# A change to a kernel

A Trainium2 kernel in raw Bass. Each change is traced through the code before it is run; then its result is given, and at the end why.

## The inputs

From the reference program:

~~~python
D_MODEL = 1024
BATCH = 1
SEQ = 512
DEPTH = 1
HEAD_DIM = 64
MIX_WIDTH = D_MODEL
FOX_WIDTH = MIX_WIDTH // 2
NSA_WIDTH = MIX_WIDTH - FOX_WIDTH
FOX_HEADS = FOX_WIDTH // HEAD_DIM
NSA_HEADS = NSA_WIDTH // HEAD_DIM
NSA_KV_HEADS = 2
NSA_GROUP = NSA_HEADS // NSA_KV_HEADS
NSA_KV_WIDTH = NSA_KV_HEADS * HEAD_DIM
Q_BLOCK = 128
CMP_BLOCK = 32
CMP_STRIDE = 16
CMP_HIDDEN = 2 * HEAD_DIM
SLC_BLOCK = 64
N_SELECT = 16
WINDOW = 512
ROPE_THETA = 10000.0
RMS_EPS = 1e-6
SLC_RATIO = SLC_BLOCK // CMP_STRIDE
CMP_PAD_LEFT = CMP_BLOCK // CMP_STRIDE - 1
N_OVERLAP = (SLC_BLOCK + CMP_BLOCK) // CMP_STRIDE - 1
IN_SPLITS = (FOX_WIDTH, FOX_WIDTH, FOX_WIDTH, FOX_HEADS, FOX_WIDTH,
             NSA_WIDTH, NSA_KV_WIDTH, NSA_KV_WIDTH, NSA_KV_WIDTH, NSA_KV_WIDTH,
             NSA_KV_WIDTH, NSA_KV_WIDTH, 3 * NSA_HEADS, NSA_WIDTH)
IN_WIDTH = 4 * FOX_WIDTH + FOX_HEADS + 2 * NSA_WIDTH + 6 * NSA_KV_WIDTH + 3 * NSA_HEADS
kernel_name = 'hybrid_fox_nsa_block'
def setup_inputs(seed: int = 0) -> dict:
    key = jax.random.key(seed)
    ks = jax.random.split(key, 16)
    f32 = jnp.float32
    def nrm(k, shape, fan_in):
        return jax.random.normal(k, shape, f32) * (fan_in ** -0.5)
    flat = CMP_BLOCK * HEAD_DIM
    return {
        'x': jax.random.normal(ks[0], (BATCH, SEQ, D_MODEL), f32),
        'c': jax.random.normal(ks[1], (BATCH, D_MODEL), f32),
        'g_pre': 1.0 + 0.05 * jax.random.normal(ks[2], (DEPTH, D_MODEL), f32),
        'g_post': 1.0 + 0.05 * jax.random.normal(ks[3], (DEPTH, D_MODEL), f32),
        'w_ada': nrm(ks[4], (DEPTH, D_MODEL, 3 * D_MODEL), D_MODEL),
        'b_ada': 0.01 * jax.random.normal(ks[5], (DEPTH, 3 * D_MODEL), f32),
        'w_in': nrm(ks[6], (DEPTH, D_MODEL, IN_WIDTH), D_MODEL),
        'b_forget': jax.random.uniform(ks[7], (DEPTH, FOX_HEADS), f32, 3.0, 6.0),
        'w_cmp_k1': nrm(ks[8], (DEPTH, flat, CMP_HIDDEN), flat),
        'w_cmp_k2': nrm(ks[9], (DEPTH, CMP_HIDDEN, HEAD_DIM), CMP_HIDDEN),
        'w_cmp_v1': nrm(ks[10], (DEPTH, flat, CMP_HIDDEN), flat),
        'w_cmp_v2': nrm(ks[11], (DEPTH, CMP_HIDDEN, HEAD_DIM), CMP_HIDDEN),
        'pe_cmp_k': 0.1 * jax.random.normal(ks[12], (DEPTH, CMP_BLOCK, HEAD_DIM), f32),
        'pe_cmp_v': 0.1 * jax.random.normal(ks[13], (DEPTH, CMP_BLOCK, HEAD_DIM), f32),
        'w_out': nrm(ks[14], (DEPTH, MIX_WIDTH, D_MODEL), MIX_WIDTH),
    }
def setup_inputs(seed=0):
    import zlib
    import numpy as np
    out = dict(_drawn_inputs(seed))
    spreads = {}
    factors = {'b_ada': 4.216, 'pe_cmp_k': 8.0, 'pe_cmp_v': 3.267}
    for name, (base, spread) in spreads.items():
        noise = np.random.default_rng([zlib.crc32(name.encode()), seed]).standard_normal(out[name].shape)
        drawn = base * np.exp(spread * noise) if base else spread * noise
        out[name] = jnp.asarray(drawn.astype(out[name].dtype))
    for name, factor in factors.items():
        out[name] = (out[name] * factor).astype(out[name].dtype)
    return out
~~~

## The kernel

This version passes the check below. Parts that the changes do not touch are left out, as marked.

~~~python
from contextlib import ExitStack
import concourse.bass as bass
from concourse import mybir
F32 = mybir.dt.float32
R32 = mybir.dt.float32r
ALU = mybir.AluOpType
ACT = mybir.ActivationFunctionType
AX_X = mybir.AxisListType.X
P = 128
SEQ = 512
DM = 1024
HD = 64
NT = SEQ // P
KD = DM // P
FOX_W = DM // 2
FOX_H = FOX_W // HD
NSA_H = FOX_H
KV_W = 2 * HD
CMP_BLOCK, CMP_STRIDE = 32, 16
NCMP = (SEQ - CMP_BLOCK) // CMP_STRIDE + 1
NC = NCMP + 1
KC = CMP_BLOCK * HD // P
EPS = 1e-6
NEG = -1.0e30
QSCALE = HD ** -0.5
C_FQ, C_FK, C_FV, C_FF = 0, FOX_W, 2 * FOX_W, 3 * FOX_W
C_FZ = C_FF + FOX_H
C_NQ = C_FZ + FOX_W
C_KC = C_NQ + FOX_W
C_VC, C_KS, C_VS, C_KW, C_VW = (C_KC + i * KV_W for i in range(1, 6))
C_NG = C_KC + 6 * KV_W
C_NZ = C_NG + 3 * NSA_H
R_C, R_GPRE, R_ADA, R_GPOST, R_PEK, R_PEV, R_END = 0, 8, 16, 40, 48, 64, 80
K_ID, K_MASK, K_CMASK, K_SEL, K_END = 0, 128, 256, 256 + NT * NC, 256 + NT * NC + 8
PROLOGUE = [("vecsT", 0)] + [("ada", n) for n in range(16)] + [("xT", d) for d in range(KD)] + [
    ("vsw", 0), ("vsw", 1), ("ffng", 0), ("kc", 0), ("ffT", 0),
    ("fv", 0), ("fv", 1), ("fv", 2), ("fv", 3), ("fq", 0), ("fk", 0)]
FILL = [
    [("fq", 1), ("fk", 1)], [("fz", 0), ("vc", 0)], [("fq", 2), ("fk", 2)], [("fz", 1), ("hidk", 0)],
    [("fq", 3), ("fk", 3)], [("fz", 2), ("kc2", 0), ("ks", 0)], [("nq", 0), ("hidv", 0)],
    [("fz", 3), ("kw", 0), ("vc2", 0)],
    [("Sc", 0)], [("PcT", 0), ("nq", 1)], [("nz", 0)], [("gate", 0)],
    [("Sc", 1), ("gate", 1)], [("PcT", 1), ("nq", 2)], [("nz", 1)], [("gate", 2)],
    [("Sc", 2), ("gate", 3)], [("PcT", 2), ("nq", 3)], [("nz", 2)], [("gate", 4)],
    [("Sc", 3), ("gate", 5)], [("PcT", 3), ("gate", 6)], [("nz", 3)], [("gate", 7)],
]
JOBS = PROLOGUE + [j for f in FILL for j in f]
JOB = {j: n for n, j in enumerate(JOBS)}
READERS = dict(vecsT="D", ada="D", xT="AD", vsw="AD", ffng="AD", kc="AD", ffT="D", fv="AD", fq="AD",
               fk="AD", fz="AD", vc="A", hidk="AD", hidv="AD", kc2="AD", vc2="AD", ks="AD", nq="AD",
               kw="AD", nz="AD", Sc="D", PcT="AD", gate="AD")
def emptied(who, n):
    return sum(who in READERS[k] for k, _ in JOBS[:n + 1])
NRAW, NSPLIT = 4, 4
def units_of(job):
    kind, i = job
    if kind == "vsw":
        return [("vs", 0), ("vw", 0)] if i == 0 else []
    if kind == "fv":
        return [("fv", i), ("fv", i + 1)] if i in (0, 2) else []
    if kind in ("hidk", "hidv"):
        return [(kind, 0), (kind, 1)]
    if kind in ("ada", "ffng", "kc", "fq", "fk", "fz", "vc", "ks", "nq", "kw", "nz", "gate"):
        return [job]
    return []
UNITS = [u for j in JOBS for u in units_of(j)] + [("wo", k) for k in range(KD)]
UNIT = {u: n for n, u in enumerate(UNITS)}
DIRECT = ("ada", "hidk", "hidv")
PREP = [u for u in UNITS if u[0] not in DIRECT]
SPLIT = [u for u in PREP if u[0] != "gate"]
SPLITN = {u: n for n, u in enumerate(SPLIT)}
TWO = ("ffng", "nq", "nz")
def dmas_of(u):
    return 2 if u[0] in TWO or (u[0] == "wo" and u[1] >= KD // 2) else 1
def landed(n):
    return 16 * sum(dmas_of(UNITS[m]) for m in range(n % NRAW, n + 1, NRAW))
JOB_OF = {u: JOB[j] for j in JOBS for u in units_of(j)}
# ... lines 78 to 80 left out
ROPED = [j for j in JOBS if j[0] in ("kc", "ks", "kw", "nq")]
ROPEN = {j: n for n, j in enumerate(ROPED)}
def rope_at(job):
    return SPLIT[SPLITN[job] + (1 if job == ("nq", 3) else 2)]
MIDJOB = [("hidk", 0), ("hidv", 0)]
def prep_after():
    out, nxt = {}, 0
    for n, j in enumerate(JOBS):
        out[j] = []
        if j[0] == "xT" and j[1] % 2 == 0 or n < JOB["xT", 0]:
            continue
        while nxt < len(PREP):
            u = PREP[nxt]
            if j[0] == "xT" and SPLITN[u] > j[1] // 2:
                break
            freed = [UNITS[r] for r in range(UNIT[u] - NRAW + 1)]
            if any(f[0] in DIRECT and JOB_OF[f] > n for f in freed):
                break
            if u[0] != "gate" and SPLITN[u] >= NSPLIT:
                before = SPLIT[SPLITN[u] - NSPLIT]
                if before[0] == "wo" or JOB_OF[before] > n:
                    break
            if u[0] == "gate" and u[1] >= 2 and JOB["gate", u[1] - 2] > n:
                break
            if u[0] == "gate" and any(PREP.index(rope_at(r)) < nxt and JOB[r] > n for r in ROPED):
                break
            out[j].append(u)
            nxt += 1
    return out, PREP[nxt:]
PREP_AFTER, PREP_LAST = prep_after()
INST = [(p, a, None) for p in range(4) for a in range(2)]
INST += [(4 + t, a, b) for t in range(4) for a in range(2) for b in range(2)]
NI = len(INST)
LAST_OF_PAIR = [max(s for s, i in enumerate(INST) if i[0] == p) for p in range(8)]
QT = [(3, 0, 0, 512), (2, 1, 0, 384), (0, 1, 384, 128), (1, 2, 0, 256)]
POFF = {q: g * 512 + c for q, g, c, _ in QT}
PTG = [[(0, 0)], [(1, 0), (3, 384)], [(2, 0)]]
PTW = [512, 512, 256]
def head_of(s):
    p, a, _ = INST[s]
    return 2 * p + a
def first_of_head(s):
    return INST[s][2] in (None, 0)
def last_of_head(s):
    return INST[s][2] in (None, 1)
def hybrid_layer_kernel(nc, x, c, g_pre, g_post, w_ada, b_ada, w_in, b_forget, w_cmp_k1, w_cmp_k2,
                        w_cmp_v1, w_cmp_v2, pe_cmp_k, pe_cmp_v, w_out, rope, consts, out):
    with ExitStack() as ctx:
        def sb(name, shape, dt=F32, scope=None):
            return (scope or ctx).enter_context(nc.sbuf_tensor(name, shape, dt))
        def sem(name):
            return ctx.enter_context(nc.semaphore(name))
        bank = [ctx.enter_context(nc.psum_tensor(f"bank{i}", [P, 512], F32)) for i in range(8)]
        S_BANK, PT_BANK, Y_BANK, PJ_BANK = bank[0:3], bank[3:5], bank[5], bank[6:8]
        hT_hi = sb("hT_hi", [P, KD, SEQ], R32)
        hT_lo = sb("hT_lo", [P, KD, SEQ], R32)
# ... lines 137 to 149 left out
        sz = sb("sz", [P, 2, SEQ])
# ... lines 151 to 184 left out
            qk_hi = sb("qk_hi", [P, 2, 2, SEQ], R32, mid)
            qk_lo = sb("qk_lo", [P, 2, 2, SEQ], R32, mid)
        with ExitStack() as late:
            x_res = sb("x_res", [P, NT, DM], F32, late)
        ctx.enter_context(nc.sbuf_tensor("hold", [P, NT, DM], F32))
# ... lines 190 to 195 left out
        y32 = sb("y32", [P, KD, SEQ])
        vf = sb("vf", [P, NT, FOX_H, 2, HD], R32)
        with ExitStack() as cmp:
            U = sb("U", [P, 2, SEQ], F32, cmp)
            B = sb("B", [P, KC, 2, NCMP], F32, cmp)
# ... lines 201 to 210 left out
        pj_ready, pj_act, pj_dve = sem("pj_ready"), sem("pj_act"), sem("pj_dve")
# ... lines 212 to 216 left out
        s_ready, max_done, exp_done, p_ready = (sem(n) for n in ("s_ready", "max_done", "exp_done", "p_ready"))
        pt_ready, pt_hi_done, pt_lo_done, pv_done = (sem(n) for n in ("pt_ready", "pt_hi_done", "pt_lo_done", "pv_done"))
        y_ready, ybot_done, y_done, y_final = (sem(n) for n in ("y_ready", "ybot_done", "y_done", "y_final"))
        c_shift, c_exp, c_prob = sem("c_shift"), sem("c_exp"), sem("c_prob")
        yh_done, yl_done = sem("yh_done"), sem("yl_done")
# ... lines 222 to 227 left out
        def _(sp):
# ... lines 229 to 232 left out
            def pieces(kind, i, dst):
# ... lines 234 to 245 left out
                    return [(dst[:, :, 0:HD], w_in_k[:, :, c0:c0 + HD]),
                            (dst[:, :, HD:P], w_in_k[:, :, c0 + 4 * HD:c0 + 5 * HD])]
                if kind == "wo":
                    if i < KD // 2:
                        return [(dst.rearrange("p k n -> p (k n)"), w_out[i * P:(i + 1) * P, :])]
                    r0 = FOX_W + (i - KD // 2) * HD
                    return [(dst[0:HD].rearrange("p k n -> p (k n)"), w_out[r0:r0 + HD, :]),
                            (dst[HD:P].rearrange("p k n -> p (k n)"), w_out[r0 + 4 * HD:r0 + 5 * HD, :])]
                c0 = first_col[kind] if kind in first_col else tile_col[kind] + i * P
# ... lines 255 to 283 left out
        def _(pool):
            own = [0]
            def link(ins):
                own[0] += 1
                ins.then_inc(pool_own, 1)
                pool.wait_ge(pool_own, own[0])
# ... lines 290 to 299 left out
            def prepare(u):
                src = raw[:, UNIT[u] % NRAW, :, :]
                if u[0] == "gate":
                    pool.wait_ge(raw_landed[UNIT[u] % NRAW], landed(UNIT[u]))
                    pool.tensor_tensor(src, src, silc[:, 0, :].unsqueeze(2).to_broadcast([P, KD, P]), ALU.mult)\
                        .then_inc(gate_prod, 1)
                    return
                n = SPLITN[u]
                w = 32 if u[0] == "ffng" else P
                pool.wait_ge(hi_done, n + 1)
                pool.tensor_tensor(w_lo[:, n % NSPLIT, :, 0:w], src[:, :, 0:w],
                                   w_hi[:, n % NSPLIT, :, 0:w].bitcast(F32), ALU.subtract).then_inc(split_done, 1)
            def rope_rest(job):
                n = ROPEN[job]
                kind, i = job
                pool.wait_ge(t_swapped, 64 * (n + 1))
                pool.wait_ge(pj_dve, emptied("D", JOB[job]))
                link(pool.tensor_tensor(t_swap[:, :], t_swap[:, :], cs[:, 1, :], ALU.mult))
                if kind == "kc":
                    pool.tensor_tensor(t_rope[:, :], t_rope[:, :], t_swap[:, :], ALU.add).then_inc(rope_done, 1)
                    return
                link(pool.tensor_tensor(t_rope[:, :], t_rope[:, :], t_swap[:, :], ALU.add))
                if kind == "nq":
                    pool.wait_ge(s_ready, 3 * (LAST_OF_PAIR[4 + i - 2] + 1))
                    hi, lo = qk_hi[:, i % 2, 0, :], qk_lo[:, i % 2, 0, :]
                else:
                    b = 0 if kind == "ks" else 1
                    hi, lo = nk_hi[:, b, :], nk_lo[:, b, :]
                link(pool.tensor_copy(hi, t_rope[:, :]))
                pool.tensor_tensor(lo, t_rope[:, :], hi.bitcast(F32), ALU.subtract).then_inc(rope_done, 1)
            def blocks(which):
                row = R_PEK if which == 0 else R_PEV
                pool.wait_ge(u_moved, 64 * (which + 1))
                if which:
                    pool.wait_ge(pj_ready, JOB["hidk", 0] + 1)
                for g in range(2):
                    src = bass.AP(tensor=U, offset=g * SEQ,
                                  ap=[[2 * SEQ, P], [2, KC], [CMP_STRIDE, NCMP]])
                    pe = vecsT[:, row:row + KC].unsqueeze(2).to_broadcast([P, KC, NCMP])
                    pool.tensor_tensor(B[:, :, g, :], src, pe, ALU.add).then_inc(b_done, 1)
            pool.wait_ge(rope_in, 16)
            pool.wait_ge(pj_dve, 1)
            for u in PREP:
                prepare(u)
                for job in ROPED:
                    if u == rope_at(job):
                        rope_rest(job)
                if u == ("vc", 0):
                    blocks(0)
                if u == ("fk", 3):
                    blocks(1)
            for m in range(NT):
                pool.wait_ge(ovar_done, m + 1)
# ... lines 353 to 355 left out
        def _(act):
# ... lines 357 to 371 left out
            def move_u(which, src):
                for g in range(2):
                    rows = src[g * HD:(g + 1) * HD, :]
                    act.dma_start(U[0:HD, g, :], rows).then_inc(u_moved, 16)
                    act.dma_start(U[HD:P, g, 0:SEQ - 1], rows[:, 1:SEQ]).then_inc(u_moved, 16)
            t_jobs = [j for j in JOBS if j[0] in ("kc", "ks", "kw", "nq", "vc")]
            def evac(job):
# ... lines 379 to 391 left out
                elif kind == "fv":
                    half, m2 = i // 2, i % 2
                    act.activation(vf[:, 2 * m2:2 * m2 + 2, 4 * half:4 * half + 4, 0, :],
                                   src[:, :].rearrange("p (m h d) -> p m h d", m=2, h=4), ACT.Copy).then_inc(pj_act, 1)
                elif kind in ("fq", "fk"):
                    if i >= 2:
                        act.wait_ge(s_ready, 3 * (LAST_OF_PAIR[i - 2] + 1))
                    w = 0 if kind == "fq" else 1
                    act.activation(qk_hi[:, i % 2, w, :], src[:, :], ACT.Copy,
                                   scale=QSCALE if w == 0 else 1.0).then_inc(pj_act, 1)
                elif kind == "ffng":
                    act.activation(gates[:, :, :], src[:, 0:NT * 32].rearrange("p (m n) -> p m n", m=NT)[:, :, 8:32],
                                   ACT.Tanh, scale=0.5).then_inc(pj_act, 1)
                elif kind in ("kc", "ks", "kw", "nq", "vc"):
                    k = t_jobs.index(job)
# ... lines 407 to 423 left out
                            act.dma_start(t_swap[32 * q:32 * q + 32, :],
                                          t_sb[32 * (q ^ 1):32 * (q ^ 1) + 32, :]).then_inc(t_swapped, 16)
                elif kind in ("fz", "nz"):
                    t = i if kind == "fz" else 4 + i
                    if t >= 2:
                        act.wait_ge(y_final, 2 * (t - 1))
                    act.activation(sz[:, t % 2, :], src[:, :], ACT.Tanh, scale=0.5).then_inc(pj_act, 1)
                elif kind in ("hidk", "hidv"):
                    act.wait_ge(fills_done, 7)
                    if kind == "hidv":
                        act.wait_ge(pj_ready, JOB["kc2", 0] + 1)
                    act.activation(hid[:, :, 0:NCMP], src[:, 0:2 * NCMP].rearrange("p (g n) -> p g n", g=2),
                                   ACT.Tanh, scale=0.5).then_inc(pj_act, 1)
# ... lines 437 to 449 left out
            def after(job):
                kind, i = job
                if kind == "kc":
                    act.wait_ge(rope_done, 1)
                    move_u(0, t_rope)
                if kind == "ffT":
                    act.wait_ge(ff_abs, 1)
                    act.activation(fe[:, :], fe[:, :], ACT.Exp, scale=-1.0).then_inc(ff_e, 1)
                    act.wait_ge(ff_e, 1)
                    act.activation(fe[:, :], fe[:, :], ACT.Ln, bias=1.0).then_inc(ff_ln, 1)
                    act.wait_ge(ff_cum, 1)
                    act.activation(cum_r[0:8, :], fc[:, :], ACT.Copy, scale=-1.0).then_inc(ff_hi, 1)
                if kind == "Sc":
                    act.wait_ge(c_shift, i + 1)
                    act.activation(pc[:, :, :, :], pc[:, :, :, :], ACT.Exp).then_inc(c_exp, 1)
# ... lines 465 to 468 left out
            def exps(s):
                for k, (q, g, col, n) in enumerate(QT):
                    if col == 0:
                        act.wait_ge(max_done, 3 * s + g + 1)
                    if k == 0 and s >= 2:
                        act.wait_ge(pt_ready, 3 * (s - 2) + 3)
                    if k == 0 and s >= 2:
                        act.wait_ge(p_ready, s - 1)
                    last = act.activation(prob[:, s % 2, POFF[q]:POFF[q] + n], S_BANK[g][:, col:col + n], ACT.Exp,
                                          bias=negm[:, s % 2, q:q + 1], scale=1.0,
                                          accum_out=psum_row[:, s % 2, q:q + 1])
                    if k != 1:
                        last.then_inc(exp_done, 1)
            def pt_copy(s, j):
                n = 3 * s + j
                act.wait_ge(pt_ready, n + 1)
                if n >= 3:
                    act.wait_ge(pv_done, n - 2)
                act.activation(pt_hi[:, j, 0:PTW[j]], PT_BANK[n % 2][:, 0:PTW[j]], ACT.Copy).then_inc(pt_hi_done, 1)
            def y_bottom(s):
                _, a, b = INST[s]
                h = head_of(s)
                if b is None:
                    act.wait_ge(pv_done, 3 * s + 3)
                else:
                    act.wait_ge(y_ready, h - FOX_H + 1)
                act.activation(ybot[HD * a:HD * a + HD, :], Y_BANK[HD:P, :], ACT.Copy).then_inc(ybot_done, 1)
            for s in range(NI + 2):
                if s < NI:
                    exps(s)
                if s >= 2 and last_of_head(s - 2):
                    y_bottom(s - 2)
                if s > NI:
                    break
                if s >= 1:
                    pt_copy(s - 1, 0)
                    pt_copy(s - 1, 1)
                for j in FILL[s] if s < NI else []:
                    evac(j)
                    if j[0] == "Sc":
                        after(j)
                if s == 0:
                    after(("kc", 0))
                if s >= 1:
                    pt_copy(s - 1, 2)
            for t in range(KD):
                act.wait_ge(pj_ready, len(JOBS))
                act.wait_ge(y_final, 2 * t + 2)
                act.activation(hT_hi[:, t, :], y32[:, t, :], ACT.Copy).then_inc(yh_done, 1)
            for m in range(NT):
                for half in range(2):
                    act.wait_ge(o_ready, 2 * m + half + 1)
                    act.wait_ge(yl_done, KD)
                    act.activation(y32[:, 2 * m + half, :], bank[2 * m + half][:, :], ACT.Square,
                                   accum_out=ssq[:, 2 * m + half:2 * m + half + 1]).then_inc(osq_done, 1)
        @block.vector
        def _(dve):
            own = [0]
            def link(ins):
                own[0] += 1
                ins.then_inc(dve_own, 1)
                dve.wait_ge(dve_own, own[0])
# ... lines 531 to 534 left out
            def evac(job):
# ... lines 536 to 543 left out
                def low(dst, hi, frm, scale=1.0):
                    dve.scalar_tensor_tensor(dst, frm, scale, hi.bitcast(F32), ALU.mult, ALU.subtract)\
                       .then_inc(pj_dve, 1)
# ... lines 547 to 584 left out
                elif kind == "fv":
                    half, m2 = i // 2, i % 2
                    v = vf[:, 2 * m2:2 * m2 + 2, 4 * half:4 * half + 4, :, :]
                    dve.tensor_tensor(v[:, :, :, 1, :], src[:, :].rearrange("p (m h d) -> p m h d", m=2, h=4),
                                      v[:, :, :, 0, :].bitcast(F32), ALU.subtract).then_inc(pj_dve, 1)
                elif kind in ("fq", "fk"):
                    w = 0 if kind == "fq" else 1
                    low(qk_lo[:, i % 2, w, :], qk_hi[:, i % 2, w, :], src[:, :], QSCALE if w == 0 else 1.0)
                elif kind == "ffng":
                    dve.tensor_copy(ffc[:, :, :], src[:, 0:NT * 32].rearrange("p (m n) -> p m n", m=NT)[:, :, 0:8])\
                       .then_inc(pj_dve, 1)
                    dve.tensor_scalar(gates[:, :, :], gates[:, :, :], 1.0, 0.5, ALU.add, ALU.mult).then_inc(gates_done, 1)
                elif kind in ("kc", "ks", "kw", "nq"):
                    r = ROPEN[job]
# ... lines 599 to 603 left out
                    dve.scalar_tensor_tensor(t_rope[:, :], src[:, :], QSCALE if kind == "nq" else 1.0, cs[:, 0, :],
                                             ALU.mult, ALU.mult).then_inc(pj_dve, 1)
                elif kind == "ffT":
# ... lines 607 to 612 left out
                    link(dve.scalar_tensor_tensor(fz[:, :], fz[:, :], 0.0, fe[:, :], ALU.min, ALU.subtract))
                    dve.tensor_tensor_scan(fc[:, :], fo[:, :], fz[:, :], 0.0, ALU.mult, ALU.add).then_inc(ff_cum, 1)
                    dve.wait_ge(ff_hi, 1)
                    dve.scalar_tensor_tensor(cum_r[32:40, :], fc[:, :], -1.0, cum_r[0:8, :].bitcast(F32),
                                             ALU.mult, ALU.subtract).then_inc(ff_lo, 1)
                elif kind in ("fz", "nz"):
                    t = i if kind == "fz" else 4 + i
                    dve.scalar_tensor_tensor(sz[:, t % 2, :], sz[:, t % 2, :], 1.0, src[:, :], ALU.add, ALU.mult)\
                       .then_inc(pj_dve, 1)
                elif kind in ("hidk", "hidv"):
                    dve.scalar_tensor_tensor(hid[:, :, 0:NCMP], hid[:, :, 0:NCMP], 1.0,
                                             src[:, 0:2 * NCMP].rearrange("p (g n) -> p g n", g=2),
                                             ALU.add, ALU.mult).then_inc(pj_dve, 1)
                elif kind == "kc2":
                    dve.scalar_tensor_tensor(kcb_lo[0:HD, 0:NC], src[0:HD, 0:NC], 0.5,
# ... lines 628 to 663 left out
            def prepare(u):
                slot = UNIT[u] % NRAW
                if u[0] == "gate":
                    dve.wait_ge(gate_prod, u[1] + 1)
                    if u[1] >= 2:
                        dve.wait_ge(pj_ready, JOB["gate", u[1] - 2] + 1)
                    dve.tensor_reduce(gsum[:, u[1] % 2, :], raw[:, slot, :, :].rearrange("p k n -> p n k"), AX_X, ALU.add)\
                       .then_inc(gate_sum, 1)
                    return
                n = SPLITN[u]
                w = 32 if u[0] == "ffng" else P
                dve.wait_ge(raw_landed[slot], landed(UNIT[u]))
                if n >= NSPLIT:
                    before = SPLIT[n - NSPLIT]
                    if before[0] == "wo":
                        dve.wait_ge(wo_used, before[1] + 1)
                    else:
                        dve.wait_ge(pj_ready, JOB_OF[before] + 1)
                dve.tensor_copy(w_hi[:, n % NSPLIT, :, 0:w], raw[:, slot, :, 0:w]).then_inc(hi_done, 1)
# ... lines 683 to 686 left out
            def maxima(s):
                if s >= 2:
                    dve.wait_ge(exp_done, 3 * (s - 1))
                for k, (q, g, col, n) in enumerate(QT):
                    if col == 0:
                        dve.wait_ge(s_ready, 3 * s + g + 1)
                    last = dve.tensor_reduce(negm[:, s % 2, q:q + 1], S_BANK[g][:, col:col + n], AX_X, ALU.max,
                                             negate=True)
                    if k != 1:
                        last.then_inc(max_done, 1)
            def y_out(s):
                p, a, _ = INST[s]
                h = head_of(s)
                r = slice(HD * a, HD * a + HD)
                dve.wait_ge(ybot_done, h + 1)
                dve.tensor_tensor(y32[r, p, :], Y_BANK[0:HD, :], ybot[r, :], ALU.add).then_inc(y_done, 1)
                dve.wait_ge(y_done, h + 1)
                dve.scalar_tensor_tensor(y32[r, p, :], y32[r, p, :], 0.5, sz[r, p % 2, :], ALU.mult, ALU.mult)\
                   .then_inc(y_final, 1)
            def pt_low(s, j):
                n = 3 * s + j
                dve.wait_ge(pt_hi_done, n + 1)
                dve.tensor_tensor(pt_lo[:, j, 0:PTW[j]], PT_BANK[n % 2][:, 0:PTW[j]],
                                  pt_hi[:, j, 0:PTW[j]].bitcast(F32), ALU.subtract).then_inc(pt_lo_done, 1)
            def normalise(s):
                p, a, b = INST[s]
                dve.wait_ge(exp_done, 3 * s + 3)
                r = rinv[:, s % 2, :]
                link(dve.reciprocal(r, psum_row[:, s % 2, :]))
                if b is not None:
                    col = 3 * (p - 4 + 4 * a) + 1 + b
                    g = bass.AP(tensor=gates, offset=col, ap=[[NT * 24, P], [24, NT]])
                    link(dve.tensor_tensor(r, r, g, ALU.mult))
                for q, _, _, n in QT:
                    last = dve.tensor_scalar(prob[:, s % 2, POFF[q]:POFF[q] + n], prob[:, s % 2, POFF[q]:POFF[q] + n],
                                             rinv[:, s % 2, q:q + 1], None, ALU.mult)
                last.then_inc(p_ready, 1)
            dve.wait_ge(gates_done, 1)
            for s in range(NI + 2):
                if s < NI:
                    maxima(s)
                if s >= 2 and last_of_head(s - 2):
                    y_out(s - 2)
                if 1 <= s <= NI:
                    pt_low(s - 1, 0)
                    pt_low(s - 1, 1)
                for j in FILL[s] if s < NI else []:
                    evac(j)
                    for u in PREP_AFTER[j]:
                        prepare(u)
                if 1 <= s <= NI:
                    pt_low(s - 1, 2)
                if s < NI:
                    normalise(s)
            for u in [u for u in PREP_LAST if u[1] < NSPLIT]:
                prepare(u)
            for t in range(KD):
                dve.wait_ge(yh_done, t + 1)
                dve.tensor_tensor(hT_lo[:, t, :], y32[:, t, :], hT_hi[:, t, :].bitcast(F32), ALU.subtract)\
                   .then_inc(yl_done, 1)
            for u in [u for u in PREP_LAST if u[1] >= NSPLIT]:
                prepare(u)
            for m in range(NT):
                for half in range(2):
# ... lines 751 to 768 left out
        def _(pe):
            def mm3(dst, l_hi, l_lo, r_hi, r_lo, start, stop):
                pe.matmul(dst, l_hi, r_hi, start=start, stop=False)
                pe.matmul(dst, l_hi, r_lo, start=False, stop=False)
                return pe.matmul(dst, l_lo, r_hi, start=False, stop=stop)
            def wait_raw(u):
                pe.wait_ge(raw_landed[UNIT[u] % NRAW], landed(UNIT[u]))
                return UNIT[u] % NRAW
            def wait_split(u):
                pe.wait_ge(split_done, SPLITN[u] + 1)
                return SPLITN[u] % NSPLIT
            def job(j):
# ... lines 781 to 860 left out
                elif kind == "Sc":
                    pe.wait_ge(rope_done, ROPEN["nq", i] + 1)
                    pe.wait_ge(pj_dve, emptied("D", JOB["kc2", 0]))
                    for m in range(NT):
                        tok = slice(m * P, (m + 1) * P)
                        last = mm3(dst[:, 64 * m:64 * m + 64], qk_hi[:, i % 2, 0, tok], qk_lo[:, i % 2, 0, tok],
                                   kcb_hi[:, :], kcb_lo[:, :], True, True)
                    last.then_inc(pj_ready, 1)
                elif kind == "PcT":
                    pe.wait_ge(c_prob, i + 1)
# ... lines 871 to 874 left out
                elif kind == "gate":
# ... lines 876 to 882 left out
                    pe.matmul(dst[:, P:2 * P], ident[0:R_END, r:r + 1].to_broadcast([R_END, P]), vecs[:, :],
                              start=True, stop=True).then_inc(pj_ready, 1)
            def scores(s):
                p, a, b = INST[s]
                r = slice(HD * a, HD * a + HD)
                slot = p % 2
                if b is None:
                    pe.wait_ge(pj_dve, emptied("D", JOB["fk", p]))
                    k_hi, k_lo = qk_hi[r, slot, 1, :], qk_lo[r, slot, 1, :]
                else:
                    pe.wait_ge(rope_done, 1 + max(ROPEN["nq", p - 4], ROPEN["ks" if b == 0 else "kw", 0]))
                    k_hi, k_lo = nk_hi[r, b, :], nk_lo[r, b, :]
                if s == 0:
                    pe.wait_ge(consts_done, 3)
                    pe.wait_ge(ff_lo, 1)
                for k, (q, g, col, n) in enumerate(QT):
                    if col == 0 and s >= 1:
                        pe.wait_ge(exp_done, 3 * (s - 1) + g + 1)
                    dst = S_BANK[g]
                    tok = slice(q * P, (q + 1) * P)
                    mm3(dst[:, col:col + n], qk_hi[r, slot, 0, tok], qk_lo[r, slot, 0, tok], k_hi[:, 0:n], k_lo[:, 0:n],
                        True, False)
                    if b is None:
                        h = head_of(s)
                        pe.matmul(dst[:, col:col + n], sel_r[:, h:h + 1].to_broadcast([P, P]), cum_r[:, 0:n],
                                  start=False, stop=False)
                    last = pe.matmul(dst[:, col + n - P:col + n], ident_r[:, :], mask_r[:, :], start=False, stop=True)
                    if k != 1:
                        last.then_inc(s_ready, 1)
            def transposes(s, j):
                n = 3 * s + j
                if j == 0:
                    pe.wait_ge(p_ready, s + 1)
                if n >= 2:
                    pe.wait_ge(pt_lo_done, n - 1)
                for kt, col in PTG[j]:
                    for q in range(kt, NT):
                        o = POFF[q] + kt * P
                        last = pe.transpose(PT_BANK[n % 2][:, col + (q - kt) * P:col + (q - kt + 1) * P],
                                            prob[:, s % 2, o:o + P], ident)
                last.then_inc(pt_ready, 1)
            def values(s, j):
                p, a, b = INST[s]
                h = head_of(s)
                pe.wait_ge(pt_lo_done, 3 * s + j + 1)
                if first_of_head(s) and j == 0 and h:
                    pe.wait_ge(y_done, h)
                for kt, col in PTG[j]:
                    w = SEQ - kt * P
                    v = vf[:, kt, h, :, :] if b is None else vn[:, kt, 2 * b + a, :, :]
                    v = v.rearrange("p s d -> p (s d)")
                    pe.matmul(Y_BANK[:, kt * P:SEQ], v, pt_hi[:, j, col:col + w],
                              start=first_of_head(s) and j == 0, stop=False)
                    last = pe.matmul(Y_BANK[:, kt * P:SEQ], v, pt_lo[:, j, col:col + w], start=False,
                                     stop=b is None and j == 2)
                last.then_inc(pv_done, 1)
                if b is not None and last_of_head(s) and j == 2:
                    g = slice(NC * a, NC * a + NC)
                    pe.wait_ge(pj_dve, emptied("D", JOB["PcT", p - 4]))
                    v = vcb[g, :, :].rearrange("p s d -> p (s d)")
                    pe.matmul(Y_BANK[:, :], v, pcT[g, 0, :], start=False, stop=False)
                    pe.matmul(Y_BANK[:, :], v, pcT[g, 1, :], start=False, stop=True).then_inc(y_ready, 1)
            for j in PROLOGUE:
                job(j)
            for s in range(NI + 2):
                if s < NI:
                    scores(s)
                if s >= 2:
                    values(s - 2, 2)
                if 1 <= s <= NI:
                    transposes(s - 1, 0)
                    transposes(s - 1, 1)
                for j in FILL[s] if s < NI else []:
                    job(j)
                if 1 <= s <= NI:
# ... lines 958 to 960 left out
            def project(kt, m):
                slot = SPLITN["wo", kt] % NSPLIT
                tok = slice(m * P, (m + 1) * P)
                for half in range(2):
                    w = slice(4 * half, 4 * half + 4)
                    last = mm3(bank[2 * m + half][:, :], hT_hi[:, kt, tok], hT_lo[:, kt, tok],
                               w_hi[:, slot, w, :], w_lo[:, slot, w, :], kt == 0, kt == KD - 1)
                    if kt == KD - 1:
                        last.then_inc(o_ready, 1)
                return last
# ... lines 971 to 988 left out
_INS = ["x", "c", "g_pre", "g_post", "w_ada", "b_ada", "w_in", "b_forget", "w_cmp_k1", "w_cmp_k2",
        "w_cmp_v1", "w_cmp_v2", "pe_cmp_k", "pe_cmp_v", "w_out"]
_STACKED = ("w_ada", "w_in", "w_cmp_k1", "w_cmp_k2", "w_cmp_v1", "w_cmp_v2", "pe_cmp_k", "pe_cmp_v", "w_out")
def _rope_tables():
    import numpy as np
    inv = (1.0 / (np.float32(10000.0) ** (np.arange(0, HD, 2, dtype=np.float32) / np.float32(HD)))).astype(np.float32)
    ang = np.arange(SEQ, dtype=np.float32)[:, None] * inv[None, :]
    cos, sin = np.cos(ang).T, np.sin(ang).T
    return np.ascontiguousarray(np.stack([np.tile(cos, (4, 1)), np.concatenate([-sin, sin, -sin, sin])], 1).astype(np.float32))
# ... lines 998 to 1010 left out
def kernel(**inputs):
# ... lines 1012 to 1022 left out
    for name, a in given.items():
        arrays[f"in_{name}_dram"] = a
        args.append(nc.dram_tensor(f"in_{name}_dram", a.shape, _mybir.dt.from_np(a.dtype), kind="ExternalInput").ap())
    args.append(nc.dram_tensor("out_0_dram", (SEQ, DM), _mybir.dt.float32, kind="ExternalOutput").ap())
# ... lines 1027 to 1030 left out
~~~

## The check

Each version is built for the chip and then run in the instruction-level simulator with its race detector on. The run must end, and the outputs must be finite and agree with the reference within bounds. A version can fail by a data race, a semaphore race, a deadlock, NaN or inf, wrong values, a read of memory that it has not written, or a refusal by the build. The simulator fills memory that was never written with NaN and refuses most reads of bytes that still belong to an earlier tile.

## Change 1, to the kernel above

~~~diff
--- before.py
+++ after.py
@@ -32,17 +32,20 @@
 C_NZ = C_NG + 3 * NSA_H
 R_C, R_GPRE, R_ADA, R_GPOST, R_PEK, R_PEV, R_END = 0, 8, 16, 40, 48, 64, 80
 K_ID, K_MASK, K_CMASK, K_SEL, K_END = 0, 128, 256, 256 + NT * NC, 256 + NT * NC + 8
+ORDER = [0, 1, 4, 2, 5, 3, 6, 7]
+PLACE = {p: k for k, p in enumerate(ORDER)}
 PROLOGUE = [("vecsT", 0)] + [("ada", n) for n in range(16)] + [("xT", d) for d in range(KD)] + [
     ("vsw", 0), ("vsw", 1), ("ffng", 0), ("kc", 0), ("ffT", 0),
     ("fv", 0), ("fv", 1), ("fv", 2), ("fv", 3), ("fq", 0), ("fk", 0)]
 FILL = [
-    [("fq", 1), ("fk", 1)], [("fz", 0), ("vc", 0)], [("fq", 2), ("fk", 2)], [("fz", 1), ("hidk", 0)],
-    [("fq", 3), ("fk", 3)], [("fz", 2), ("kc2", 0), ("ks", 0)], [("nq", 0), ("hidv", 0)],
-    [("fz", 3), ("kw", 0), ("vc2", 0)],
-    [("Sc", 0)], [("PcT", 0), ("nq", 1)], [("nz", 0)], [("gate", 0)],
-    [("Sc", 1), ("gate", 1)], [("PcT", 1), ("nq", 2)], [("nz", 1)], [("gate", 2)],
-    [("Sc", 2), ("gate", 3)], [("PcT", 2), ("nq", 3)], [("nz", 2)], [("gate", 4)],
-    [("Sc", 3), ("gate", 5)], [("PcT", 3), ("gate", 6)], [("nz", 3)], [("gate", 7)],
+    [("fq", 1), ("fk", 1)], [("fz", 0), ("ks", 0)],
+    [("nq", 0), ("vc", 0)], [("fz", 1), ("kw", 0)],
+    [("hidk", 0), ("kc2", 0)], [("Sc", 0), ("hidv", 0), ("vc2", 0)], [("PcT", 0), ("nz", 0)], [("fq", 2), ("fk", 2)],
+    [("nq", 1)], [("fz", 2)],
+    [("Sc", 1), ("gate", 0)], [("PcT", 1), ("nz", 1)], [("fq", 3)], [("fk", 3)],
+    [("nq", 2), ("gate", 1)], [("fz", 3)],
+    [("Sc", 2), ("gate", 2)], [("PcT", 2), ("nz", 2)], [("nq", 3)], [("gate", 3), ("gate", 4)],
+    [("Sc", 3), ("gate", 5)], [("PcT", 3), ("nz", 3)], [("gate", 6)], [("gate", 7)],
 ]
 JOBS = PROLOGUE + [j for f in FILL for j in f]
 JOB = {j: n for n, j in enumerate(JOBS)}
@@ -71,7 +74,7 @@
 SPLITN = {u: n for n, u in enumerate(SPLIT)}
 TWO = ("ffng", "nq", "nz")
 def dmas_of(u):
-    return 2 if u[0] in TWO or (u[0] == "wo" and u[1] >= KD // 2) else 1
+    return 2 if u[0] in TWO or (u[0] == "wo" and ORDER[u[1]] >= KD // 2) else 1
 def landed(n):
     return 16 * sum(dmas_of(UNITS[m]) for m in range(n % NRAW, n + 1, NRAW))
 JOB_OF = {u: JOB[j] for j in JOBS for u in units_of(j)}
@@ -84,34 +87,38 @@
     return SPLIT[SPLITN[job] + (1 if job == ("nq", 3) else 2)]
 MIDJOB = [("hidk", 0), ("hidv", 0)]
 def prep_after():
-    out, nxt = {}, 0
+    out, nxt, gate = {}, 0, 0
     for n, j in enumerate(JOBS):
         out[j] = []
         if j[0] == "xT" and j[1] % 2 == 0 or n < JOB["xT", 0]:
             continue
-        while nxt < len(PREP):
-            u = PREP[nxt]
+        while ("gate", gate) in JOB and n >= JOB["gate", gate] - 2:
+            if any(PREP.index(rope_at(r)) < PREP.index(("gate", gate)) and JOB[r] > n for r in ROPED):
+                break
+            if gate >= 2 and JOB["gate", gate - 2] > n:
+                break
+            out[j].append(("gate", gate))
+            gate += 1
+        while nxt < len(SPLIT):
+            u = SPLIT[nxt]
             if j[0] == "xT" and SPLITN[u] > j[1] // 2:
                 break
             freed = [UNITS[r] for r in range(UNIT[u] - NRAW + 1)]
-            if any(f[0] in DIRECT and JOB_OF[f] > n for f in freed):
+            if any(f[0] in DIRECT and JOB_OF[f] > n or f[0] == "gate" and f[1] >= gate for f in freed):
                 break
-            if u[0] != "gate" and SPLITN[u] >= NSPLIT:
+            if SPLITN[u] >= NSPLIT:
                 before = SPLIT[SPLITN[u] - NSPLIT]
                 if before[0] == "wo" or JOB_OF[before] > n:
                     break
-            if u[0] == "gate" and u[1] >= 2 and JOB["gate", u[1] - 2] > n:
-                break
-            if u[0] == "gate" and any(PREP.index(rope_at(r)) < nxt and JOB[r] > n for r in ROPED):
-                break
             out[j].append(u)
             nxt += 1
-    return out, PREP[nxt:]
+    return out, SPLIT[nxt:]
 PREP_AFTER, PREP_LAST = prep_after()
-INST = [(p, a, None) for p in range(4) for a in range(2)]
-INST += [(4 + t, a, b) for t in range(4) for a in range(2) for b in range(2)]
+INST = [(p, a, b) for p in ORDER for a in range(2) for b in ((None,) if p < 4 else (0, 1))]
 NI = len(INST)
-LAST_OF_PAIR = [max(s for s, i in enumerate(INST) if i[0] == p) for p in range(8)]
+LAST_H = JOB["nz", 3]
+Y_SPLIT = {22: (0, 1, 2), 23: (3, 4), 24: (5,), 25: (6, 7)}
+LAST_STEP = [max(s for s, i in enumerate(INST) if i[0] == p) for p in ORDER]
 QT = [(3, 0, 0, 512), (2, 1, 0, 384), (0, 1, 384, 128), (1, 2, 0, 256)]
 POFF = {q: g * 512 + c for q, g, c, _ in QT}
 PTG = [[(0, 0)], [(1, 0), (3, 384)], [(2, 0)]]
@@ -119,6 +126,9 @@
 def head_of(s):
     p, a, _ = INST[s]
     return 2 * p + a
+def heads_before(s):
+    p, a, _ = INST[s]
+    return 2 * PLACE[p] + a
 def first_of_head(s):
     return INST[s][2] in (None, 0)
 def last_of_head(s):
@@ -246,9 +256,10 @@
                     return [(dst[:, :, 0:HD], w_in_k[:, :, c0:c0 + HD]),
                             (dst[:, :, HD:P], w_in_k[:, :, c0 + 4 * HD:c0 + 5 * HD])]
                 if kind == "wo":
-                    if i < KD // 2:
-                        return [(dst.rearrange("p k n -> p (k n)"), w_out[i * P:(i + 1) * P, :])]
-                    r0 = FOX_W + (i - KD // 2) * HD
+                    pair = ORDER[i]
+                    if pair < KD // 2:
+                        return [(dst.rearrange("p k n -> p (k n)"), w_out[pair * P:(pair + 1) * P, :])]
+                    r0 = FOX_W + (pair - KD // 2) * HD
                     return [(dst[0:HD].rearrange("p k n -> p (k n)"), w_out[r0:r0 + HD, :]),
                             (dst[HD:P].rearrange("p k n -> p (k n)"), w_out[r0 + 4 * HD:r0 + 5 * HD, :])]
                 c0 = first_col[kind] if kind in first_col else tile_col[kind] + i * P
@@ -320,8 +331,9 @@
                     return
                 link(pool.tensor_tensor(t_rope[:, :], t_rope[:, :], t_swap[:, :], ALU.add))
                 if kind == "nq":
-                    pool.wait_ge(s_ready, 3 * (LAST_OF_PAIR[4 + i - 2] + 1))
-                    hi, lo = qk_hi[:, i % 2, 0, :], qk_lo[:, i % 2, 0, :]
+                    k = PLACE[4 + i]
+                    pool.wait_ge(s_ready, 3 * (LAST_STEP[k - 2] + 1))
+                    hi, lo = qk_hi[:, k % 2, 0, :], qk_lo[:, k % 2, 0, :]
                 else:
                     b = 0 if kind == "ks" else 1
                     hi, lo = nk_hi[:, b, :], nk_lo[:, b, :]
@@ -344,9 +356,9 @@
                 for job in ROPED:
                     if u == rope_at(job):
                         rope_rest(job)
-                if u == ("vc", 0):
+                if u == ("kw", 0):
                     blocks(0)
-                if u == ("fk", 3):
+                if u == ("fk", 2):
                     blocks(1)
             for m in range(NT):
                 pool.wait_ge(ovar_done, m + 1)
@@ -394,10 +406,11 @@
                     act.activation(vf[:, 2 * m2:2 * m2 + 2, 4 * half:4 * half + 4, 0, :],
                                    src[:, :].rearrange("p (m h d) -> p m h d", m=2, h=4), ACT.Copy).then_inc(pj_act, 1)
                 elif kind in ("fq", "fk"):
-                    if i >= 2:
-                        act.wait_ge(s_ready, 3 * (LAST_OF_PAIR[i - 2] + 1))
+                    k = PLACE[i]
+                    if k >= 2:
+                        act.wait_ge(s_ready, 3 * (LAST_STEP[k - 2] + 1))
                     w = 0 if kind == "fq" else 1
-                    act.activation(qk_hi[:, i % 2, w, :], src[:, :], ACT.Copy,
+                    act.activation(qk_hi[:, k % 2, w, :], src[:, :], ACT.Copy,
                                    scale=QSCALE if w == 0 else 1.0).then_inc(pj_act, 1)
                 elif kind == "ffng":
                     act.activation(gates[:, :, :], src[:, 0:NT * 32].rearrange("p (m n) -> p m n", m=NT)[:, :, 8:32],
@@ -424,10 +437,10 @@
                             act.dma_start(t_swap[32 * q:32 * q + 32, :],
                                           t_sb[32 * (q ^ 1):32 * (q ^ 1) + 32, :]).then_inc(t_swapped, 16)
                 elif kind in ("fz", "nz"):
-                    t = i if kind == "fz" else 4 + i
-                    if t >= 2:
-                        act.wait_ge(y_final, 2 * (t - 1))
-                    act.activation(sz[:, t % 2, :], src[:, :], ACT.Tanh, scale=0.5).then_inc(pj_act, 1)
+                    k = PLACE[i if kind == "fz" else 4 + i]
+                    if k >= 2:
+                        act.wait_ge(y_final, 2 * (k - 1))
+                    act.activation(sz[:, k % 2, :], src[:, :], ACT.Tanh, scale=0.5).then_inc(pj_act, 1)
                 elif kind in ("hidk", "hidv"):
                     act.wait_ge(fills_done, 7)
                     if kind == "hidv":
@@ -493,28 +506,29 @@
                 else:
                     act.wait_ge(y_ready, h - FOX_H + 1)
                 act.activation(ybot[HD * a:HD * a + HD, :], Y_BANK[HD:P, :], ACT.Copy).then_inc(ybot_done, 1)
+            def y_high(k):
+                t = ORDER[k]
+                act.wait_ge(pj_ready, LAST_H + 1)
+                act.wait_ge(y_final, 2 * k + 2)
+                act.activation(hT_hi[:, t, :], y32[:, t, :], ACT.Copy).then_inc(yh_done, 1)
             for s in range(NI + 2):
+                if 1 <= s <= NI:
+                    pt_copy(s - 1, 0)
+                    pt_copy(s - 1, 1)
                 if s < NI:
                     exps(s)
                 if s >= 2 and last_of_head(s - 2):
                     y_bottom(s - 2)
-                if s > NI:
-                    break
-                if s >= 1:
-                    pt_copy(s - 1, 0)
-                    pt_copy(s - 1, 1)
                 for j in FILL[s] if s < NI else []:
                     evac(j)
                     if j[0] == "Sc":
                         after(j)
                 if s == 0:
                     after(("kc", 0))
-                if s >= 1:
+                for k in Y_SPLIT.get(s, ()):
+                    y_high(k)
+                if 1 <= s <= NI:
                     pt_copy(s - 1, 2)
-            for t in range(KD):
-                act.wait_ge(pj_ready, len(JOBS))
-                act.wait_ge(y_final, 2 * t + 2)
-                act.activation(hT_hi[:, t, :], y32[:, t, :], ACT.Copy).then_inc(yh_done, 1)
             for m in range(NT):
                 for half in range(2):
                     act.wait_ge(o_ready, 2 * m + half + 1)
@@ -589,7 +603,8 @@
                                       v[:, :, :, 0, :].bitcast(F32), ALU.subtract).then_inc(pj_dve, 1)
                 elif kind in ("fq", "fk"):
                     w = 0 if kind == "fq" else 1
-                    low(qk_lo[:, i % 2, w, :], qk_hi[:, i % 2, w, :], src[:, :], QSCALE if w == 0 else 1.0)
+                    k = PLACE[i]
+                    low(qk_lo[:, k % 2, w, :], qk_hi[:, k % 2, w, :], src[:, :], QSCALE if w == 0 else 1.0)
                 elif kind == "ffng":
                     dve.tensor_copy(ffc[:, :, :], src[:, 0:NT * 32].rearrange("p (m n) -> p m n", m=NT)[:, :, 0:8])\
                        .then_inc(pj_dve, 1)
@@ -616,8 +631,8 @@
                     dve.scalar_tensor_tensor(cum_r[32:40, :], fc[:, :], -1.0, cum_r[0:8, :].bitcast(F32),
                                              ALU.mult, ALU.subtract).then_inc(ff_lo, 1)
                 elif kind in ("fz", "nz"):
-                    t = i if kind == "fz" else 4 + i
-                    dve.scalar_tensor_tensor(sz[:, t % 2, :], sz[:, t % 2, :], 1.0, src[:, :], ALU.add, ALU.mult)\
+                    k = PLACE[i if kind == "fz" else 4 + i]
+                    dve.scalar_tensor_tensor(sz[:, k % 2, :], sz[:, k % 2, :], 1.0, src[:, :], ALU.add, ALU.mult)\
                        .then_inc(pj_dve, 1)
                 elif kind in ("hidk", "hidv"):
                     dve.scalar_tensor_tensor(hid[:, :, 0:NCMP], hid[:, :, 0:NCMP], 1.0,
@@ -696,12 +711,12 @@
                         last.then_inc(max_done, 1)
             def y_out(s):
                 p, a, _ = INST[s]
-                h = head_of(s)
+                h = heads_before(s)
                 r = slice(HD * a, HD * a + HD)
                 dve.wait_ge(ybot_done, h + 1)
                 dve.tensor_tensor(y32[r, p, :], Y_BANK[0:HD, :], ybot[r, :], ALU.add).then_inc(y_done, 1)
                 dve.wait_ge(y_done, h + 1)
-                dve.scalar_tensor_tensor(y32[r, p, :], y32[r, p, :], 0.5, sz[r, p % 2, :], ALU.mult, ALU.mult)\
+                dve.scalar_tensor_tensor(y32[r, p, :], y32[r, p, :], 0.5, sz[r, PLACE[p] % 2, :], ALU.mult, ALU.mult)\
                    .then_inc(y_final, 1)
             def pt_low(s, j):
                 n = 3 * s + j
@@ -721,30 +736,31 @@
                     last = dve.tensor_scalar(prob[:, s % 2, POFF[q]:POFF[q] + n], prob[:, s % 2, POFF[q]:POFF[q] + n],
                                              rinv[:, s % 2, q:q + 1], None, ALU.mult)
                 last.then_inc(p_ready, 1)
+            def y_low(k):
+                t = ORDER[k]
+                dve.wait_ge(yh_done, k + 1)
+                dve.tensor_tensor(hT_lo[:, t, :], y32[:, t, :], hT_hi[:, t, :].bitcast(F32), ALU.subtract)\
+                   .then_inc(yl_done, 1)
             dve.wait_ge(gates_done, 1)
             for s in range(NI + 2):
+                if 1 <= s <= NI:
+                    pt_low(s - 1, 0)
+                    pt_low(s - 1, 1)
                 if s < NI:
                     maxima(s)
                 if s >= 2 and last_of_head(s - 2):
                     y_out(s - 2)
-                if 1 <= s <= NI:
-                    pt_low(s - 1, 0)
-                    pt_low(s - 1, 1)
+                if s < NI:
+                    normalise(s)
                 for j in FILL[s] if s < NI else []:
                     evac(j)
                     for u in PREP_AFTER[j]:
                         prepare(u)
+                for k in Y_SPLIT.get(s, ()):
+                    y_low(k)
                 if 1 <= s <= NI:
                     pt_low(s - 1, 2)
-                if s < NI:
-                    normalise(s)
-            for u in [u for u in PREP_LAST if u[1] < NSPLIT]:
-                prepare(u)
-            for t in range(KD):
-                dve.wait_ge(yh_done, t + 1)
-                dve.tensor_tensor(hT_lo[:, t, :], y32[:, t, :], hT_hi[:, t, :].bitcast(F32), ALU.subtract)\
-                   .then_inc(yl_done, 1)
-            for u in [u for u in PREP_LAST if u[1] >= NSPLIT]:
+            for u in PREP_LAST:
                 prepare(u)
             for m in range(NT):
                 for half in range(2):
@@ -863,7 +879,8 @@
                     pe.wait_ge(pj_dve, emptied("D", JOB["kc2", 0]))
                     for m in range(NT):
                         tok = slice(m * P, (m + 1) * P)
-                        last = mm3(dst[:, 64 * m:64 * m + 64], qk_hi[:, i % 2, 0, tok], qk_lo[:, i % 2, 0, tok],
+                        k = PLACE[4 + i] % 2
+                        last = mm3(dst[:, 64 * m:64 * m + 64], qk_hi[:, k, 0, tok], qk_lo[:, k, 0, tok],
                                    kcb_hi[:, :], kcb_lo[:, :], True, True)
                     last.then_inc(pj_ready, 1)
                 elif kind == "PcT":
@@ -885,7 +902,7 @@
             def scores(s):
                 p, a, b = INST[s]
                 r = slice(HD * a, HD * a + HD)
-                slot = p % 2
+                slot = PLACE[p] % 2
                 if b is None:
                     pe.wait_ge(pj_dve, emptied("D", JOB["fk", p]))
                     k_hi, k_lo = qk_hi[r, slot, 1, :], qk_lo[r, slot, 1, :]
@@ -925,8 +942,8 @@
                 p, a, b = INST[s]
                 h = head_of(s)
                 pe.wait_ge(pt_lo_done, 3 * s + j + 1)
-                if first_of_head(s) and j == 0 and h:
-                    pe.wait_ge(y_done, h)
+                if first_of_head(s) and j == 0 and s:
+                    pe.wait_ge(y_done, heads_before(s))
                 for kt, col in PTG[j]:
                     w = SEQ - kt * P
                     v = vf[:, kt, h, :, :] if b is None else vn[:, kt, 2 * b + a, :, :]
@@ -945,13 +962,13 @@
             for j in PROLOGUE:
                 job(j)
             for s in range(NI + 2):
+                if 1 <= s <= NI:
+                    transposes(s - 1, 0)
+                    transposes(s - 1, 1)
                 if s < NI:
                     scores(s)
                 if s >= 2:
                     values(s - 2, 2)
-                if 1 <= s <= NI:
-                    transposes(s - 1, 0)
-                    transposes(s - 1, 1)
                 for j in FILL[s] if s < NI else []:
                     job(j)
                 if 1 <= s <= NI:
@@ -961,9 +978,10 @@
             def project(kt, m):
                 slot = SPLITN["wo", kt] % NSPLIT
                 tok = slice(m * P, (m + 1) * P)
+                pair = ORDER[kt]
                 for half in range(2):
                     w = slice(4 * half, 4 * half + 4)
-                    last = mm3(bank[2 * m + half][:, :], hT_hi[:, kt, tok], hT_lo[:, kt, tok],
+                    last = mm3(bank[2 * m + half][:, :], hT_hi[:, pair, tok], hT_lo[:, pair, tok],
                                w_hi[:, slot, w, :], w_lo[:, slot, w, :], kt == 0, kt == KD - 1)
                     if kt == KD - 1:
                         last.then_inc(o_ready, 1)
~~~

### Trace

1. The hunks in order.
- Constants: `ORDER`, `PLACE` are new, and `FILL` is rearranged, so `JOBS`, `UNITS`, `SPLIT` and numbers derived from them move.
- `dmas_of`, `pieces`: `wo` unit i loads pair `ORDER[i]` (raw slots, `raw_landed`).
- `prep_after`: gates and splits get separate cursors; `PREP_LAST` holds only splits.
- `INST`, `LAST_STEP`, `Y_SPLIT`, `LAST_H`, `heads_before`: order of the 24 steps.
- Pool: `rope_rest` uses place slots; `blocks(0)` moves to after `kw`, `blocks(1)` to after `("fk", 2)` (`u_moved`, `b_done`, B).
- Scalar and Vector: `qk_hi`, `qk_lo` and `sz` are indexed by place; `pt_copy`/`pt_low` come earlier; `normalise` precedes the fills; `y_high`/`y_low` enter the loop.
- Tensor: `Sc`, `scores`, `values`, `project` use places; transposes precede scores.

2. Orders and steps. `PLACE` is 0:0, 1:1, 4:2, 2:3, 5:4, 3:5, 6:6, 7:7. `INST` has pair 0 at s 0-1, 1 at 2-3, 4 at 4-7, 2 at 8-9, 5 at 10-13, 3 at 14-15, 6 at 16-19, 7 at 20-23. `LAST_STEP` is [1,3,7,9,13,15,19,23] and NI is 24. `heads_before` yields 0 to 15 in execution order, which agrees with `y_done` and `ybot_done`, counted once per head.

3. Job numbers. `vecsT` 0, `ada` 1-16, `xT` 17-24, `vsw` 25-26, `ffng` 27, `kc` 28, `ffT` 29, `fv` 30-33, `fq0` 34, `fk0` 35, `fq1` 36, `fk1` 37, `fz0` 38, `ks` 39, `nq0` 40, `vc` 41, `fz1` 42, `kw` 43, `hidk` 44, `kc2` 45, `Sc0` 46, `hidv` 47, `vc2` 48, `PcT0` 49, `nz0` 50, `fq2` 51, `fk2` 52, `nq1` 53, `fz2` 54, and so on to `gate7` 76.

4. Unit numbers. `ada` 0-15, `vs` 16, `vw` 17, `ffng` 18, `kc` 19, `fv` 20-23, `fq0` 24, `fk0` 25, `fq1` 26, `fk1` 27, `fz0` 28, `ks` 29, `nq0` 30, `vc` 31, `fz1` 32, `kw` 33, `hidk` 34 and 35, `hidv` 36 and 37, `nz0` 38, `fq2` 39, `fk2` 40, `nq1` 41, `fz2` 42, `gate0` 43. In `SPLIT`, which omits the hidden weights and gates, `kw` is 17, `nz0` 18, `fq2` 19, `fk2` 20.

5. Ropes: does pair 4 get its keys in time? `ROPED` is kc 0, ks 1, nq0 2, kw 3, nq1 4, nq2 5, nq3 6. `scores(4)` waits `rope_done` 3 and `scores(5)` waits 4. `rope_at` gives ks after `vc`, nq0 after `fz1`, kw after `fq2`. Split 19 (`fq2`) needs `hidk` (unit 39-4 = 35, job 44) and `vc` (job 41), so it is prepared at job 44 in step 4, before step 5's scores. The count is reachable provided Pool passes `nz0` and `blocks(0)`.

6. `blocks(0)`: it follows `prepare(("kw",0))`, split 17, whose earlier holder of the slot is split 13, `ks`, job 39. Vector therefore prepares `kw` at job 39, before `hidk`, job 44. `u_moved` 64 comes from `after(("kc", 0))` in step 0. `hidk` can get its block data.

7. `blocks(1)`: does the point after `("fk", 2)` come before `hidv` needs it? Pool runs `prepare(u)` and only then `if u == ("fk", 2): blocks(1)`. `prepare(fk2)` starts with `pool.wait_ge(hi_done, n + 1)`, which is 21. Only Vector's `prepare` raises `hi_done`, once per split in `SPLIT` order, so Vector must have prepared `fk2`.

8. When Vector prepares `fk2`: in `prep_after`, `freed` is `UNITS[0..36]`, since 40 - 4 = 36. Unit 36 is `("hidv", 0)`, a `DIRECT` unit. The test `f[0] in DIRECT and JOB_OF[f] > n` breaks for every n below 47. Split 16 (`fz1`, job 42) is no further limit. So `fk2` goes into `out[("hidv", 0)]`, at n = 47. The build loop is `evac(j)` and then `for u in PREP_AFTER[j]: prepare(u)`, so `fk2` is prepared after Vector's `evac(("hidv", 0))`.

9. What that evac needs: it reads `src` for `hidv` in `dve.scalar_tensor_tensor(hid...)`, after the Scalar tanh of the same PSUM result. Both depend on Tensor having done job 47. Tensor's `hidv` multiplies the compression blocks in `B`, and the value half of `B` is written by `blocks(1)` with `.then_inc(b_done, 1)`. The Tensor lines that wait on `b_done` lie in a left-out part of `job`; a correct kernel must order `hidv` behind `blocks(1)`, most likely by that wait, since `B` is one buffer and `blocks(1)` overwrites the key blocks only after `JOB["hidk", 0] + 1`.

10. The cycle, then: Tensor `hidv` waits for `b_done` of `blocks(1)`; Pool stands at `prepare(fk2)` before it, waiting `hi_done` 21; Vector reaches that preparation only after `evac(hidv)`, which waits for Tensor. Each engine runs its own stream in order, so none can skip ahead.

11. Could a left-out line undo this? Lines 78 to 80 stand after `JOB_OF` and may adjust entries, presumably for `vs` or `fv`. Even if `hidv` were listed earlier, the memory gives the same answer: `fk2` has raw slot 40 % 4 = 0 and `hidv` unit 0 has slot 36 % 4 = 0. The weights of `fk2` cannot land in that slot until Tensor has read the `hidv` weights, which happens in job 47; and Vector waits `raw_landed[slot], landed(UNIT[u])` before `hi_done`. The cycle would merely run through the load instead.

12. Comparison with the earlier anchor: before the change, `FILL` had `fq3, fk3` between `hidk` and `hidv`. `fk3` stood four units after `fz1`, so its preparation came before `hidv` and the anchor was safe. Now `nz0, fq2, fk2` all follow `hidv`. `fq2` (unit 39, limit 35) would still be prepared at job 44; `fk2` is one unit too late.

13. Gates: can Vector's out-of-order gates wait on a Pool that is behind? Past the stall, `gate0` comes at job 54, after `fz2` (split 22, prepared at job 50); `gate1` at 60, after `nq2` (prepared at 54); `gate3` at 67, after `nq3` (prepared at 60); `gate6` at 73. Each preceding split is already issued, and the ropes that Pool passes before each gate belong to earlier jobs, so `gate_prod` is reachable and this part closes.

14. Slots by place: `nq1` waits `s_ready` 3*(7+1) = 24, the end of pair 4, which held slot 0; `fq2` (place 3) waits 3*(3+1) = 12, the end of pair 1. Both are earlier than the waiting step. `y_high(0..2)` at step 22 needs `y_final` 6 and `LAST_H + 1` = 75, available from step 21. No second fault appears there.

15. Weighing: the stall is the same on every schedule. Vector stops at `evac(hidv)`, Pool at `hi_done` 21, Tensor at job 47, all in step 5, long before any output is written. The new slots and counts seem sound, and nothing seen fails earlier. The forecast is a deadlock; the residual doubt lies in the left-out `b_done` wait.

Verdict before the run: it deadlocks (chance of passing: 4 in 100).

### Result

The version deadlocked.

~~~text
DeadlockException: Deadlock detected!
simulate(): machine quiescent with 6 timeline(s) still parked — deadlock:
  Core 0: PE waits for PL, PL waits for DVE, DVE waits for PE.
  Core 0: PE is stuck at I-3598 (EventSemaphore, just before kernel.py:862): b_done (Sem141) is 2 and must be >= 4. PL I-310 (TensorTensor, kernel.py:351) would add 1, but comes 2 instructions after I-307, where PL is stuck; 1 more instruction would add to it.
  Core 0: PL is stuck at I-307 (TensorTensor, kernel.py:321): hi_done (Sem105) is 20 and must be >= 21. DVE I-1608 (TensorCopy, kernel.py:697) would add 1, but comes 3 instructions after I-1604, where DVE is stuck; 18 more instructions would add to it.
  Core 0: DVE is stuck at I-1604 (EventSemaphore, just before kernel.py:638): pj_ready (Sem128) is 47 and must be >= 48. PE I-3615 (Matmult, kernel.py:862) would add 1, but comes 16 instructions after I-3598, where PE is stuck; 29 more instructions would add to it.
  Core 0: ACT is stuck at I-639 (EventSemaphore, just before kernel.py:448): pj_ready (Sem128) is 47 and must be >= 48. PE I-3615 (Matmult, kernel.py:862) would add 1, but comes 16 instructions after I-3598, where PE is stuck; 29 more instructions would add to it.
  Core 0: SP is stuck at I-139 (DMACopy, kernel.py:286): raw_used (Sem104) is 1 and must be >= 2. PE I-3606 (Matmult, kernel.py:862) would add 1, but comes 8 instructions after I-3598, where PE is stuck.
~~~

## Trying a fix

Step 10 found this cycle: PE lacks `b_done` 4, PL stops in `prepare(("fk", 2))` at `hi_done` 20 of 21, DVE at `pj_ready` 47 of 48. The moved `blocks(1)` anchor is the fault; `("fq", 2)`, prepared at job 44, is the last safe split.

~~~diff
--- before.py
+++ after.py
@@ -359,5 +359,5 @@
                 if u == ("kw", 0):
                     blocks(0)
-                if u == ("fk", 2):
+                if u == ("fq", 2):
                     blocks(1)
             for m in range(NT):
~~~

After `("fq", 2)` Pool needs only `hi_done` 20, which the message shows reached. The `kw` rope still precedes `blocks(1)`, so `rope_done` 4 does not depend on job 44, and the wait on `hidk` still guards `B`. Gate, slot and head counts recounted from the printed lines close. The risk is what the stall hid after step 5: reused buffers and the early `y_high`, whose partner waits are partly left out. Chance of passing: 83 in 100.

The patched version passed the check.

The run confirms that the cycle is gone and that the rest completes in the simulator; the patched version was not run on a chip. The patch cures the fault: only the anchor moves, so Pool now issues `blocks(1)` before its subtraction for `("fk", 2)`. Two forecast claims are false. "needs only `hi_done` 20" omits the waits in `rope_rest` and `blocks`; and `rope_done` 4 does depend on job 44, after which Vector prepares `("fq", 2)`. The lines that bring `u_moved` to the 128 that `blocks(1)` waits for are left out; the run shows that the count is reached.

## Why change 1 failed

An operation that feeds a job has to stand at a point that its engine can reach before that job is done: nothing up to that point may wait for the job, directly, through a buffer that the job frees, or through another engine's in-order stream. The rule comes from `prep_after` and the in-order streams. Before the change, `("fk", 3)` reused the raw slot of `fz1` and so did not wait for `hidv`. A chip would hang too (not run): the Trainium skill's page on hangs names unsatisfiable semaphore waits as a cause.

The trace in hindsight. The forecast of a deadlock was right. Step 8 decided it, and steps 7 and 10 close the ring. One phrase of step 9 is false: `B` has no value half, since its third axis is `g` and `blocks(1)` overwrites both `g` parts that `blocks(0)` wrote; the argument does not depend on it. Step 9 inferred the `b_done` wait from left-out lines, and the message confirms it. Step 11 guessed at lines 78 to 80. The failing run stops in step 5, so it says nothing about steps 13 and 14; the patched version's pass supports them in the simulator.

To carry over. When a job list is reordered and a side task is anchored to a unit in another engine's preparation order, check that neither the anchor's preparation nor anything before it in either engine's stream waits, directly or through a buffer to be freed, for the job that consumes the side task's result.
